# A change to a kernel

A Trainium2 kernel in raw Bass. Each change is traced through the code before it is run; then its result is given, and at the end why.

## The inputs

From the reference program:

~~~python
D_MODEL = 2048
BATCH = 1
SEQ = 256
DEPTH = 1
HEAD_DIM = 128
ROPE_THETA = 10000.0
NORM_EPS = 1e-6
Q_BLOCK = 128
NEG_INF = -1e30
TINY = 1e-30
NSA_HEADS = 8
NSA_KV_GROUPS = 2
NSA_HPG = NSA_HEADS // NSA_KV_GROUPS
CMP_BLOCK = 32
CMP_STRIDE = 16
CMP_HIDDEN = 256
SEL_BLOCK = 64
SEL_TOPK = 16
SEL_Q_CHUNK = 32
FORCED_SCORE = 1e4
WINDOW = 512
FOX_HEADS = 8
PEER_HEADS = 8
PEER_N_KEYS = 128
PEER_N_EXPERTS = PEER_N_KEYS * PEER_N_KEYS
PEER_KEY_DIM = 256
PEER_HALF = PEER_KEY_DIM // 2
PEER_TOPK = 16
PEER_TOKEN_CHUNK = 128
NSA_Q_W = NSA_HEADS * HEAD_DIM
NSA_KV_W = NSA_KV_GROUPS * HEAD_DIM
NSA_GATE_W = 3 * NSA_HEADS
FOX_W = FOX_HEADS * HEAD_DIM
IN_WIDTHS = (NSA_Q_W, NSA_KV_W, NSA_KV_W, NSA_KV_W, NSA_KV_W, NSA_KV_W, NSA_KV_W, NSA_GATE_W, FOX_W, FOX_W, FOX_W, FOX_HEADS, D_MODEL, D_MODEL)
IN_TOTAL = sum(IN_WIDTHS)
kernel_name = 'nsa_fox_peer_hybrid_block'
_drawn_inputs = setup_inputs
def setup_inputs(seed: int = 0) -> dict:
    key = jax.random.key(seed)
    ks = jax.random.split(key, 24)
    f32 = jnp.float32
    def nrm(k, shape, scale):
        return jax.random.normal(k, shape, f32) * scale
    return {
        'x': nrm(ks[0], (BATCH, SEQ, D_MODEL), 1.0),
        'norm_mix_gain': 1.0 + nrm(ks[1], (DEPTH, D_MODEL), 0.05),
        'w_in': nrm(ks[2], (DEPTH, D_MODEL, IN_TOTAL), D_MODEL ** -0.5),
        'nsa_gate_bias': nrm(ks[3], (DEPTH, NSA_GATE_W), 0.1),
        'fox_forget_bias': 3.0 + nrm(ks[4], (DEPTH, FOX_HEADS), 0.5),
        'merge_gate_bias': nrm(ks[5], (DEPTH, 2 * D_MODEL), 0.1),
        'k_cmp_pos': nrm(ks[6], (DEPTH, CMP_BLOCK, HEAD_DIM), 0.1),
        'k_cmp_w1': nrm(ks[7], (DEPTH, CMP_BLOCK * HEAD_DIM, CMP_HIDDEN), (CMP_BLOCK * HEAD_DIM) ** -0.5),
        'k_cmp_w2': nrm(ks[8], (DEPTH, CMP_HIDDEN, HEAD_DIM), CMP_HIDDEN ** -0.5),
        'v_cmp_pos': nrm(ks[9], (DEPTH, CMP_BLOCK, HEAD_DIM), 0.1),
        'v_cmp_w1': nrm(ks[10], (DEPTH, CMP_BLOCK * HEAD_DIM, CMP_HIDDEN), (CMP_BLOCK * HEAD_DIM) ** -0.5),
        'v_cmp_w2': nrm(ks[11], (DEPTH, CMP_HIDDEN, HEAD_DIM), CMP_HIDDEN ** -0.5),
        'w_up_nsa': nrm(ks[12], (DEPTH, NSA_Q_W, D_MODEL), NSA_Q_W ** -0.5),
        'w_up_fox': nrm(ks[13], (DEPTH, FOX_W, D_MODEL), FOX_W ** -0.5),
        'w_out': nrm(ks[14], (DEPTH, D_MODEL, D_MODEL), D_MODEL ** -0.5),
        'norm_ffn_gain': 1.0 + nrm(ks[15], (DEPTH, D_MODEL), 0.05),
        'peer_w_query': nrm(ks[16], (DEPTH, D_MODEL, PEER_HEADS * PEER_KEY_DIM), D_MODEL ** -0.5),
        'peer_sub_keys_1': nrm(ks[17], (DEPTH, PEER_HEADS, PEER_N_KEYS, PEER_HALF), PEER_HALF ** -0.5),
        'peer_sub_keys_2': nrm(ks[18], (DEPTH, PEER_HEADS, PEER_N_KEYS, PEER_HALF), PEER_HALF ** -0.5),
        'peer_expert_down': nrm(ks[19], (DEPTH, PEER_N_EXPERTS, D_MODEL), D_MODEL ** -0.5),
        'peer_expert_up': nrm(ks[20], (DEPTH, PEER_N_EXPERTS, D_MODEL), 0.5),
        'norm_final_gain': 1.0 + nrm(ks[21], (D_MODEL,), 0.05),
    }
def setup_inputs(seed=0):
    import zlib
    import numpy as np
    out = dict(_drawn_inputs(seed))
    spreads = {}
    factors = {'nsa_gate_bias': 2.92, 'k_cmp_pos': 4.273}
    for name, (base, spread) in spreads.items():
        noise = np.random.default_rng([zlib.crc32(name.encode()), seed]).standard_normal(out[name].shape)
        drawn = base * np.exp(spread * noise) if base else spread * noise
        out[name] = jnp.asarray(drawn.astype(out[name].dtype))
    for name, factor in factors.items():
        out[name] = (out[name] * factor).astype(out[name].dtype)
    return out
~~~

## The kernel

This version passes the check below. Parts that the changes do not touch are left out, as marked.

~~~python
from contextlib import ExitStack
import numpy as np
import concourse.bass as bass
from concourse import mybir
F32 = mybir.dt.float32
F32R = mybir.dt.float32r
U32 = mybir.dt.uint32
ALU = mybir.AluOpType
ACT = mybir.ActivationFunctionType
AX_X = mybir.AxisListType.X
P = 128
SEQ = 256
D = 2048
HALVES = SEQ // P
HD = 128
ROT = HD // 2
KC = D // P
NSA_H, GROUPS, HPG = 8, 2, 4
FOX_H = 8
CMP_STRIDE, CMP_BLOCK, CMP_HID = 16, 32, 256
NCMP = SEQ // CMP_STRIDE - CMP_BLOCK // CMP_STRIDE + 1
CMP_ROWS = 32
SCALE = float(HD) ** -0.5
# ... lines 24 to 27 left out
PEER_H, NKEYS, TOPK = 8, 128, 16
SLOTS = PEER_H * TOPK
LOWEST = -3.0e38
# ... lines 31 to 35 left out
    at = 0
# ... lines 37 to 73 left out
KPP = 4
GATES0, UPS0, OUT0, QRY0, NBLK = 11, 19, 23, 27, 31
# ... lines 76 to 82 left out
GS = 8
GPH = SLOTS // GS
RING = 8
LATE_H = 4
DENSE = (SLOTS, LATE_H * TOPK)
LATE = SLOTS - DENSE[1]
# ... lines 89 to 94 stand in the diff
LATE_EARLY = (1, 3, 5, 7, 9, 11, 13, 15)
LATE_C0 = 17
LATE_TWICE = 12
LATE_A = 32
# ... lines 99 to 103 left out
def build(nc, x, norm_mix_gain, w_in, nsa_gate_bias, fox_forget_bias, merge_gate_bias, k_cmp_pos, k_cmp_w1,
          k_cmp_w2, v_cmp_pos, v_cmp_w1, v_cmp_w2, w_up_nsa, w_up_fox, w_out, norm_ffn_gain, peer_w_query,
          peer_sub_keys_1, peer_sub_keys_2, peer_expert_down, peer_expert_up, norm_final_gain, consts, out):
    with ExitStack() as ctx:
        def sem(name):
            return ctx.enter_context(nc.semaphore(name))
        base = -(-nc.sbuf_base // 512) * 512
        def at(name, shape, kb, dt=F32):
            n = int(np.prod(shape[1:])) * 4
            assert base + kb * 1024 + n <= nc.sbuf_usable_end, name
            return nc.alloc_sbuf_tensor_at(name, shape, dt, offset=int(base + kb * 1024))
# ... lines 115 to 134 left out
        ident = const("ident")
# ... lines 136 to 146 left out
        ffn_row = at("ffn_row", [P, D], 122)
# ... lines 148 to 160 left out
        xn = at("xn", [P, HALVES, D], 162)
# ... lines 162 to 172 left out
        sq = at("sq", [P, HALVES, D], 106)
        down_rows = [at(f"down_rows{r}", [P, D], 42 + 8 * r if r < 4 else 8 * r - 22) for r in range(RING)]
        onehot = [at(f"onehot{half}", [P, PEER_H, TOPK, TOPK], kb) for half, kb in enumerate((114, 178))]
# ... lines 176 to 180 left out
        top = at("top", [P, HALVES, PEER_H, TOPK], 200)
        pos = at("pos", [P, HALVES, PEER_H, TOPK], 201, U32)
        gw = [at(f"gw{half}", [P, PEER_H, TOPK], kb) for half, kb in enumerate((202.5, 202))]
        eidx = at("eidx", [P, HALVES, SLOTS], 203, U32)
# ... lines 185 to 190 stand in the diff
        wT = at("wT", [P, P], 4.5)
        W = at("W", [P, HALVES, NKEYS, P], 10)
        oh = at("oh", [P, 2, 2, BT, NKEYS], 186)
        U_AT = (154, 162, 194, 138)
        u_raw = [at(f"u_raw{r}", [P, D], kb) for r, kb in enumerate(U_AT)]
        u_lo = [at(f"u_lo{r}", [P, D], kb, F32R) for r, kb in enumerate(U_AT)]
        u_hi = at("u_hi", [P, 2, D], 178, F32R)
        c_hi = at("c_hi", [P, 2, HALVES, P], 204, F32R)
        c_lo = [at("c_lo0", [P, HALVES, P], 206, F32R), at("c_lo1", [P, HALVES, P], 202.5, F32R)]
        late_rows = [at(f"late_rows{r}", [P, D], kb) for r, kb in enumerate(LATE_AT)]
        key12 = at("key12", [P, 2, SLOTS], 5)
        eidf = at("eidf", [P, SLOTS], 6)
# ... lines 203 to 234 left out
        psum = ctx.enter_context(nc.psum_tensor("psum", [P, 8, 512], F32))
# ... lines 236 to 294 left out
        lo_done = sem("lo_done")
        piece_used = sem("piece_used")
# ... lines 297 to 315 left out
        ks_ps = sem("ks_ps")
        topk_read = sem("topk_read")
        soft_in = sem("soft_in")
        soft_exp = sem("soft_exp")
        eidx_done = sem("eidx_done")
        xres_in = sem("xres_in")
        late_in = [sem(f"late_in{r}") for r in range(len(LATE_AT))]
# ... lines 323 to 328 stand in the diff
        num_ps = sem("num_ps")
        numT_done = sem("numT_done")
        inner_done = sem("inner_done")
        tanh_done = sem("tanh_done")
# ... lines 333 to 366 left out
        SCORE_BANKS = ((2, 3, 6, 7), (4, 5, 6, 7))
        def uses(b):
            return b + 1 + 2 * (1 if not isinstance(b, int) or b > CMP_AFTER else 0)
        def kT_of(kind, h):
            return qkfT[:, FOX_H + h, :] if kind == "fox" else kswT[:, ("sel", "win").index(kind), h // HPG, :]
        def q_of(kind, h):
            return qkfT[:, h, :] if kind == "fox" else qnT[:, h, :]
        def v_of(kind, h, kb):
            if kind == "fox":
                return vf[:, kb, h * HD:(h + 1) * HD]
            return kvsw[:, kb, ("sel", "win").index(kind), GROUPS + h // HPG, :]
        def head_slot(kind, h):
            return h if kind == "fox" else FOX_H + h
        def o_place(hs):
# ... lines 381 to 386 stand in the diff
        late_step = late_step[:2 * LATE]
        assert len(late_step) == 2 * LATE
        late_slot, late_turn, late_before = [], [], []
        last_op = {}
        for j, i in enumerate(late_step):
# ... lines 392 to 401 left out
        def _(sp):
            sp.dma_start(x_in[:, 0, :], x_v[:, 0, :]).then_inc(x_loaded[0], 16)
            sp.dma_start(x_in[:, 1, :], x_v[:, 1, :]).then_inc(x_loaded[1], 16)
            for dst, src in ((rows[0:32, 0, :], merge_gate_bias[0].rearrange("(c p) -> c p", p=P)),
# ... lines 406 to 408 left out
                sp.dma_start(dst, src).then_inc(setup_loaded, 16)
            def load(b, src, first=False):
                for p in range(PIECES):
                    if not first:
                        sp.wait_ge(lo_done, 4 * (b - 1) + p + 1)
                    sp.dma_start(raw[:, p], src(p)).then_inc(raw_loaded[p], 16)
            def w_in_piece(col):
                return lambda p: w_in_v[:, KPP * p:KPP * p + KPP, col]
            for b in range(GATES0):
                col = W_IN_COL[b]
                if b == CMP_AFTER + 1:
                    for kv, w1 in enumerate((k_cmp_w1, v_cmp_w1)):
                        w1_v = w1[0].rearrange("(r d) h -> d r h", d=HD)
                        for p in range(PIECES):
                            if kv == 0:
                                sp.wait_ge(lo_done, 4 * (b - 1) + p + 1)
                            else:
                                sp.wait_ge(cmp_used, p + 1)
                            sp.dma_start(raw[:, p].rearrange("p k n -> p (k n)").rearrange("p (r h) -> p r h", h=CMP_HID),
                                         w1_v[:, 8 * p:8 * p + 8, :]).then_inc(raw_loaded[p], 16)
                    for p in range(PIECES):
                        sp.wait_ge(cmp_used, PIECES + p + 1)
                        sp.dma_start(raw[:, p], w_in_piece(slice(col, col + 512))(p)).then_inc(raw_loaded[p], 16)
                else:
                    load(b, w_in_piece(slice(col, col + 512)), first=b == 0)
            with sp.Fori(0, UPS0 - GATES0) as i:
# ... lines 435 to 438 left out
            sp.wait_ge(o_hi_done, 16)
            sp.dma_start(xres[:], x_v).then_inc(xres_loaded, 16)
# ... lines 441 to 443 left out
            for c in range(4):
                cs = slice(512 * c, 512 * c + 512)
                load(QRY0 + c, lambda p: w_q_v[:, KPP * p:KPP * p + KPP, cs])
            up_v = peer_expert_up[0].rearrange("(c p) d -> p c d", p=P)
# ... lines 448 to 454 stand in the diff
                    sp.wait_ge(chunk_used, i - 3)
                sp.dma_start(u_raw[i % 4][:], up_v[:, i, :]).then_inc(u_loaded[i % 4], 16)
            sp.wait_ge(late_used, 2 * LATE)
            sp.dma_start(final_row[:], norm_final_gain.unsqueeze(0).partition_broadcast(P)).then_inc(row_loaded, 16)
            for half in range(HALVES):
                for q, cs in enumerate(OUT_COLS):
                    sp.wait_ge(y_done, 2 * half + q + 1)
                    sp.dma_start(out_v[:, half, cs], xn[:, half, cs]).then_inc(stored, 16)
            sp.wait_ge(stored, 2 * 16 * HALVES)
        @block.tensor
        def _(pe):
            def mm(*a, **k):
                return nc.tensor.matmul(*a, skip_group_check=True, **k)
# ... lines 468 to 472 left out
            nc.tensor.transpose(psum[:, 7, 64:128], rows[:, 1, :], ident[0:64, 0:64]).then_inc(cols_ps, 1)
# ... lines 474 to 483 left out
            def nat_piece(hi, lo, p, banks, n=512, kpp=KPP, w0=0):
                for k in range(kpp):
                    kk = kpp * p + k
                    for half in range(HALVES):
# ... lines 488 to 491 left out
                        last = mm(o, act_lo[:, kk, t], hi[:, k, :], start=False, stop=kk == KC - 1)
                return last
            def tr_piece(hi, lo, ahi, alo, k0, bank, nk):
                for k in range(KPP):
                    kk = k0 + k
                    for c in range(4):
# ... lines 498 to 502 left out
                        last = mm(o, lo[:, k, cs], ahi[:, kk, :], start=False, stop=kk == nk - 1)
                return last
            def weight_block(b, par, kind, before=None, behind=None):
                bank = (2 if kind in ("nat", "tr") else 4) * par
                for p in range(PIECES):
                    if before:
                        before(p)
                    pe.wait_ge(lo_done, b * 4 + (p + 1))
# ... lines 511 to 513 left out
                    if kind in ("nat", "out"):
                        last = nat_piece(hi, lo, p, [psum[:, bank, :], psum[:, bank + 1, :]])
                    elif kind in ("tr", "qry"):
                        last = tr_piece(hi, lo, act_hi, act_lo, KPP * p, bank, KC)
                    else:
                        fox = p // 2
                        last = tr_piece(hi, lo, o_hi[:, 8 * fox:8 * fox + 8], o_lo[:, 8 * fox:8 * fox + 8],
                                        KPP * (p % 2), bank + 2 * fox, 2 * KPP)
                    last.then_inc(piece_used, 1)
# ... lines 523 to 529 left out
            def after(b):
                if b == 1:
# ... lines 532 to 534 left out
                    for k in range(KC):
                        mm(o, gf_hi[:, k, :], act_hi[:, k, :], start=k == 0, stop=False)
                        mm(o, gf_hi[:, k, :], act_lo[:, k, :], start=False, stop=False)
                        last = mm(o, gf_lo[:, k, :], act_hi[:, k, :], start=False, stop=k == KC - 1)
# ... lines 539 to 545 left out
                if b == 4:
# ... lines 547 to 553 left out
                    for kv in range(2):
                        for p in range(PIECES):
                            pe.wait_ge(raw_loaded[p], 16 * (CMP_AFTER + 2 + kv))
                            w1 = raw[:, p].rearrange("p k n -> p (k n)").rearrange("p (r h) -> p r h", h=CMP_HID)
                            for r in range(8):
                                at_ = CMP_ROWS * (r % 4)
                                last = mm(psum[at_:at_ + CMP_ROWS, 6 + kv, 0:CMP_HID], flat[:, kv, 8 * p + r, :], w1[:, r, :],
                                          start=p == 0 and r < 4, stop=p == PIECES - 1 and r >= 4)
                            last.then_inc(cmp_used, 1)
                if b == 5:
                    pe.wait_ge(hidp_done, 1)
                    for kv in range(2):
                        last = mm(psum[0:GROUPS * NCMP, 6 + kv, CMP_HID:2 * CMP_HID],
# ... lines 567 to 623 left out
                if b == 10:
# ... lines 625 to 627 left out
                    for half in range(HALVES):
                        for h in range(NSA_H):
                            last = mm(psum[:, 7, (half * NSA_H + h) * 16:(half * NSA_H + h) * 16 + NCMP],
# ... lines 631 to 640 left out
            def score(u):
# ... lines 642 to 648 left out
                for half in range(HALVES):
                    n = P * (half + 1)
                    o = S[:, P * half:P * half + n]
                    last = mm(o, q[:, half * P:(half + 1) * P], k[:, 0:n], start=True, stop=kind != "fox")
                    if kind == "fox":
                        last = mm(o, aug[:, h, half * P:(half + 1) * P], abT[:, 1, 0:n], start=False, stop=True)
# ... lines 655 to 729 left out
            def key_scores(half, pair):
                for j in range(4 * pair, 4 * pair + 4):
                    last = mm(psum[:, SCORE_BANKS[half][pair], (j % 4) * NKEYS:(j % 4 + 1) * NKEYS],
                              qT[:, j, half * P:(half + 1) * P], keysT[:, j, :], start=True, stop=True)
                return last
            def scores_behind(c):
                def behind(p):
                    if p == 0:
                        pe.wait_ge(actA, QRY0 + c - 8)
                        pe.wait_ge(dveA, QRY0 + c - 8)
                        key_scores(0, c - 1).then_inc(ks_ps, 1)
                return behind
            for c in range(4):
                pe.wait_ge(dveA, QRY0 + c - 9)
                if c >= 2:
                    pe.wait_ge(actA, QRY0 + c - 9)
                weight_block(QRY0 + c, (QRY0 + c) % 2, "qry", before=beside_norm(xn, KC) if c == 0 else None,
                             behind=scores_behind(c) if c > 0 else None)
# ... lines 748 to 762 stand in the diff
            def numbers_T_twice():
                pe.wait_ge(num_done, 2)
                pe.wait_ge(numT_done, 1)
                for a in range(2):
                    for l in range(2):
                        ins = mm(psum[a * PAIRS:(a + 1) * PAIRS, 0, l * P:(l + 1) * P], key12[:, l, 0:DENSE[1]], ident,
                                 start=True, stop=True)
                ins.then_inc(num_ps, 1)
            def weights_T_twice():
                pe.wait_ge(w_done, 2)
                pe.wait_ge(wT_done, 1)
                for a in range(2):
                    ins = mm(psum[a * PAIRS:(a + 1) * PAIRS, 1, 0:P], gw[1].rearrange("p h s -> p (h s)")[:, 0:DENSE[1]], ident,
                             start=True, stop=True)
                ins.then_inc(w_ps, 1)
            def spread(b):
# ... lines 779 to 782 left out
                for q in range(BT):
                    ins = mm(psum[:, 2 + b % 2, q * P:(q + 1) * P], oh[:, 0, b % 2, q, :], oh[:, 1, b % 2, q, :],
                             start=True, stop=True)
                ins.then_inc(W_ps, 1)
            def spread_pairs(b):
                bank, par = 2 * (b % 2), b % 2
                pe.wait_ge(W_out, NB + (b - 1 if b >= 2 else 0))
                for _ in range(IDLE):
                    mm(psum[:, bank, 0:P], W[:, 1, 0, :], W[:, 1, 0, :], start=True, stop=True)
                pe.wait_ge(oh_ready, NB + b + 1)
                for q in range(BT):
                    for a in range(2):
                        rows_ = slice(a * PAIRS, (a + 1) * PAIRS)
# ... lines 796 to 803 stand in the diff
                    pe.wait_ge(topk_read, 5)
                    for c in range(4):
                        last = mm(psum[:, 4 + c, :], ident, xres[:, 0, 512 * c:512 * c + 512], start=True, stop=False)
                    last.then_inc(xres_in, 1)
                spread(b)
            weights_T_twice()
            pe.wait_ge(numT_done, 2)
# ... lines 811 to 815 left out
            def up_chunk(i, q, first=False, end=False):
                pe.wait_ge(u_lo_done, i + 1)
                pe.wait_ge(c_lo_done, i + 1)
                for half in range(HALVES):
                    hi, lo = c_hi[:, q % 2, 1 - half, :], c_lo[q % 2][:, 1 - half, :]
                    for c in range(4):
# ... lines 822 to 824 left out
                        last = mm(o, lo, u_hi[:, q % 2, n], start=False, stop=end)
                    last.then_inc(half_summed if half == 0 else chunk_used, 1)
# ... lines 827 to 834 left out
        def _(pool):
            n = [0]
            def seq(ins):
                ins.then_inc(pool_seq, 1)
                n[0] += 1
            def rope(x1, x2, cos, sin, t1, t2, done, count):
                tt = nc.gpsimd.tensor_tensor
# ... lines 842 to 849 left out
                tt(x2, x2, t1, ALU.add).then_inc(done, 1)
# ... lines 851 to 854 left out
            def ld(dst, src):
                pool.dma_start(dst, src).then_inc(late_loaded, 16)
# ... lines 857 to 882 left out
            def gather(rows, table, half, slot, landed):
                nc.gpsimd.indirect_dma_start(rows[:], None, table, bass.IndirectOffsetOnAxis(
                    ap=eidx[:, half, slot:slot + 1], axis=0)).then_inc(landed, 16)
            for t in range(NG * GS):
# ... lines 887 to 899 stand in the diff
                    pool.wait_ge(chunk_used, i - 1)
                nc.gpsimd.tensor_tensor(c_lo[i % 2][:], W[:, :, i, :], f32(c_hi[:, i % 2]), ALU.subtract).then_inc(c_lo_done, 1)
            def late_gather(j):
                r = late_slot[j]
                if late_before[j] is not None:
                    pool.wait_ge(late_used, late_before[j] + 1)
                elif LATE_FREE[r] == 0:
# ... lines 907 to 909 left out
                gather(late_rows[r], (peer_expert_down if j < LATE else peer_expert_up)[0], 1, DENSE[1] + j % LATE,
# ... lines 911 to 922 left out
        def _(act):
            A = nc.scalar.activation
            n = [0]
            def seq(ins):
                ins.then_inc(act_seq, 1)
                n[0] += 1
# ... lines 929 to 931 left out
            def norm_stats(src, junk, i, half):
                seq(A(junk[:, half, :], src[:, half, :], ACT.Square, accum_out=ss[:, i:i + 1]))
                act.wait_ge(act_seq, n[0])
                A(rms[:, i:i + 1], ss[:, i:i + 1], ACT.Sqrt, bias=eps[:, 0:1], scale=1.0 / D).then_inc(squares, 1)
            def split_x(n0, gain, q):
                for k in range(4 * q, 4 * q + 4):
                    act.wait_ge(xT_ps, n0 + k + 1)
                    A(act_hi[:, k, :], psum[:, X_BANKS[n0 > 0][k % 4], 0:SEQ], ACT.Copy,
                      scale=cols[:, gain + k:gain + k + 1]).then_inc(act_hi_done, 1)
# ... lines 941 to 944 left out
            def hi_piece(b, p):
                act.wait_ge(raw_loaded[p], uses(b) * 16)
                if not (isinstance(b, int) and b == 0 and p < 2):
                    act.wait_ge(piece_used, b * 4 + (p - 1))
                nc.scalar.copy(w_hi[:, p % 2], raw[:, p]).then_inc(hi_done, 1)
            act.wait_ge(half_sum, 1)
            act.wait_ge(act_seq, n[0])
            A(rms[:, 0:HALVES], ss[:, 0:HALVES], ACT.Sqrt, bias=eps[:, 0:1], scale=1.0 / D).then_inc(squares, 1)
            act.wait_ge(cols_ps, 1)
            nc.scalar.copy(cols[:], psum[:, 7, 0:P]).then_inc(cols_done, 1)
            hi_piece(0, 0)
            act.wait_ge(cols_done, 1)
            def evac(b):
                act.wait_ge(piece_used, 4 * (b + 1))
                bank = psum[:, bank_of(b), :]
                two = bank.rearrange("p (c t) -> p c t", t=SEQ)
                if b < 2:
                    dst = qn[:, 0, 4 * b:4 * b + 4, :].rearrange("p h d -> p (h d)")
                elif b == 2:
                    dst, bank = kvcT[:, 0], two
                elif b < 5:
                    dst = kvsw[:, 0, b - 3].rearrange("p h d -> p (h d)")
                elif b < 9:
                    dst, bank = qkfT[:, 4 * (b - 5):4 * (b - 5) + 2, :], two
                elif b < 11:
                    dst = vf[:, 0, 512 * (b - 9):512 * (b - 9) + 512]
                else:
                    c = b - QRY0
                    dst, bank = qT[:, 4 * c:4 * c + 2, :], psum[:, 4 * (b % 2), :].rearrange("p (c t) -> p c t", t=SEQ)
                nc.scalar.copy(dst, bank).then_inc(actA, 1)
# ... lines 975 to 1109 left out
            def part_squares(c):
                act.wait_ge(dveA, OUT0 + c - 7)
                for half in range(HALVES):
                    ins = A(xn[:, half, 512 * c:512 * c + 512], xres[:, half, 512 * c:512 * c + 512], ACT.Square,
                            accum_out=ss4[:, half, c:c + 1])
# ... lines 1115 to 1125 left out
            A(rms[:, HALVES:2 * HALVES], ss[:, HALVES:2 * HALVES], ACT.Sqrt, bias=eps[:, 0:1],
              scale=1.0 / D).then_inc(squares, 1)
# ... lines 1128 to 1146 left out
            def final_stats(half):
                i = 2 * HALVES + half
                if half == 0:
                    act.wait_ge(half_summed, NKEYS)
                    src = psum[:, 4:8, :].rearrange("p k n -> p (k n)")
                else:
                    act.wait_ge(x2_done, 1)
                    src = xres[:, 1, :]
                seq(A(xn[:, half, :], src, ACT.Square, accum_out=ss[:, i:i + 1]))
                act.wait_ge(act_seq, n[0])
                A(rms[:, i:i + 1], ss[:, i:i + 1], ACT.Sqrt, bias=eps[:, 0:1], scale=1.0 / D).then_inc(squares, 1)
            def soft_pairs(pairs):
                for k in pairs:
                    half, h = k // 4, 2 * (k % 4)
                    soft_exp_of(k + 1, half, h, h + 2)
            def numbers_out():
                act.wait_ge(num_ps, 1)
                nc.scalar.copy(numT[:, 0].rearrange("p l t -> p (l t)"), psum[:, 0, 0:2 * P]).then_inc(numT_done, 1)
            def numbers_out_pairs():
# ... lines 1166 to 1170 left out
                ins.then_inc(numT_done, 1)
            def weights_out():
                act.wait_ge(w_ps, 1)
                nc.scalar.copy(wT[:], psum[:, 1, 0:P]).then_inc(wT_done, 1)
# ... lines 1175 to 1181 left out
            def gelu_tanh_of(half):
                act.wait_ge(inner_done, half + 1)
                hs = slice(0, DENSE[half] // TOPK)
                A(pabf[:, 1, hs], pabf[:, 0, hs], ACT.Tanh, scale=GELU_C0).then_inc(tanh_done, 1)
            def late_tanh(turn):
                act.wait_ge(inner_done, HALVES + turn)
                A(late_g[:, 1], late_g[:, 0], ACT.Tanh, scale=GELU_C0).then_inc(tanh_done, 1)
            dists = [0]
            def one_hots_0(b):
# ... lines 1191 to 1193 left out
                for q in range(BT):
                    for l in range(2):
                        if l == 0 or q >= DVE_ROWS:
                            A(oh[:, l, par, q, :], iota128[:], ACT.Abs, bias=numT[:, 0, 1 - l, BT * b + q:BT * b + q + 1],
                              scale=-1.0).then_inc(dist_done, 1)
# ... lines 1199 to 1201 left out
                A(oh[:, 1, par, DVE_ROWS:], oh[:, 1, par, DVE_ROWS:], ACT.Relu, bias=1.0, scale=-1.0).then_inc(rows_done, 1)
                act.wait_ge(rows_done, b + 1)
                for q in range(DVE_ROWS, BT):
                    ins = A(oh[:, 1, par, q, :], oh[:, 1, par, q, :], ACT.Copy, scale=wT[:, BT * b + q:BT * b + q + 1])
                ins.then_inc(oh2_ready, 1)
            def spread_out(b):
                act.wait_ge(W_ps, b + 1)
                nc.scalar.copy(W[:, 1, :, BT * b:BT * b + BT].rearrange("p i t -> p t i"),
                               psum[:, 2 + b % 2, :].rearrange("p (t i) -> p t i", i=NKEYS)).then_inc(W_out, 1)
            def spread_pairs_out(b):
                act.wait_ge(W_ps, NB + b + 1)
                bank = 2 * (b % 2)
                for a in range(2):
                    t = a * PAIRS + BT * b
# ... lines 1216 to 1224 stand in the diff
                act.wait_ge(u_loaded[i % 4], 16 * (i // 4 + 1))
                if i == 1:
                    act.wait_ge(W_ps, NB + NB1)
                if i >= 2:
                    act.wait_ge(chunk_used, i - 1)
                nc.scalar.copy(u_hi[:, i % 2, :], u_raw[i % 4][:]).then_inc(u_hi_done, 1)
            act.wait_ge(ks_ps, 5)
# ... lines 1232 to 1246 left out
            def c_high(i):
                if i >= 2:
                    act.wait_ge(chunk_used, i - 1)
                nc.scalar.copy(c_hi[:, i % 2], W[:, :, i, :]).then_inc(c_hi_done, 1)
# ... lines 1251 to 1269 left out
        def _(dve):
            V = nc.vector
            tt, ts, stt = V.tensor_tensor, V.tensor_scalar, V.scalar_tensor_tensor
            n = [0]
            def seq(ins):
                ins.then_inc(dve_seq, 1)
                n[0] += 1
# ... lines 1277 to 1282 left out
            V.memset(eps, EPS).then_inc(const_done, 1)
# ... lines 1284 to 1298 left out
            V.tensor_tensor_reduce(out=sq[:, 1, :], in0=x_in[:, 1, :], in1=x_in[:, 1, :], scale=1.0, scalar=0.0,
                                   op0=ALU.mult, op1=ALU.add, accum_out=ss[:, 1:2]).then_inc(half_sum, 1)
# ... lines 1301 to 1308 left out
            def evac(b):
# ... lines 1310 to 1312 left out
                if b < 2:
                    dst = qn[:, 1, 4 * b:4 * b + 4, :].rearrange("p h d -> p (h d)")
                elif b == 2:
                    dst, bank = kvcT[:, 1], two
                elif b < 5:
                    dst = kvsw[:, 1, b - 3].rearrange("p h d -> p (h d)")
                elif b < 9:
                    dst, bank = qkfT[:, 4 * (b - 5) + 2:4 * (b - 5) + 4, :], two
                elif b < 11:
                    dst = vf[:, 1, 512 * (b - 9):512 * (b - 9) + 512]
# ... lines 1323 to 1331 left out
                else:
                    c = b - QRY0
                    dst, bank = qT[:, 4 * c + 2:4 * c + 4, :], two
# ... lines 1335 to 1489 left out
            def up_out(c):
# ... lines 1491 to 1494 left out
                for x_, o in ((0, up_a), (1, up_b)):
                    ps = psum[:, bank + 2 * x_:bank + 2 * x_ + 2, :].rearrange("p k t -> p (k t)")
                    g = gateT[:, 16 * x_ + 4 * c:16 * x_ + 4 * c + 4, :].rearrange("p k t -> p (k t)")
                    last = stt(o[:].rearrange("p k t -> p (k t)"), g, 1.0, ps, ALU.add, ALU.mult)
# ... lines 1499 to 1530 left out
            def top_lists(half, h):
# ... lines 1532 to 1536 left out
                if h % 2 == 1 and (half == 0 or h == PEER_H - 1):
                    V.sem_inc(topk_read, 1)
# ... lines 1539 to 1545 left out
            def topk_end(half, h0, h1):
# ... lines 1547 to 1550 left out
                tt(g, top[:, half, hs], top[:, half, hs, 0:1].to_broadcast([P, nh, TOPK]), ALU.subtract).then_inc(soft_in, 1)
# ... lines 1552 to 1574 left out
                V.tensor_copy(eidx[:, half, ks], eidf[:, ks]).then_inc(eidx_done, 1)
                if h1 == PEER_H:
                    V.sem_inc(num_done, 1)
            def topk_weights(count, half, h0, h1):
                hs = slice(h0, h1)
                g = gw[half][:, hs]
                dve.wait_ge(soft_exp, count)
                seq(V.tensor_reduce(wsum[:, 0, hs], g, AX_X, ALU.add))
                settle()
                seq(V.reciprocal(wsum[:, 1, hs], wsum[:, 0, hs]))
                settle()
                seq(tt(g, g, wsum[:, 1, hs].unsqueeze(2).to_broadcast([P, h1 - h0, TOPK]), ALU.mult))
                settle()
# ... lines 1588 to 1590 left out
            V.tensor_reduce(ss[:, HALVES:2 * HALVES], ss4[:], AX_X, ALU.add).then_inc(ms_done, 1)
            inverse_rms(HALVES, 2)
            scale_rows(xn, xres, HALVES, 0)
            scale_rows(xn, xres, HALVES, 1)
            lo_x(KC, FFN_G, 0)
            scale_rows(xn, xres, HALVES, 2)
            lo_piece(QRY0, 1)
            lo_x(KC, FFN_G, 1)
            scale_rows(xn, xres, HALVES, 3)
# ... lines 1600 to 1614 stand in the diff
            lo_piece(QRY0, 3)
            with_gain(0)
            for c in (1, 2):
                b = QRY0 + c
# ... lines 1619 to 1629 left out
                dve.wait_ge(ks_ps, c)
                top_lists(0, 2 * c - 2)
                lo_piece(b, 3)
                top_lists(0, 2 * c - 1)
# ... lines 1634 to 1645 stand in the diff
                seq(tt(g1, a, a, ALU.mult))
                settle()
                seq(ts(g2, g1, GELU_C1, 1.0, ALU.mult, ALU.add))
                settle()
                tt(g1, g2, a, ALU.mult).then_inc(inner_done, 1)
            def gelu_outer(turn, a, g, g1, g2, done):
                dve.wait_ge(tanh_done, turn)
                seq(stt(g1, g2, 1.0, a, ALU.add, ALU.mult))
# ... lines 1654 to 1660 stand in the diff
                gelu_outer(half + 1, a, gw[half].rearrange("p h s -> p (h s)")[:, 0:DENSE[half]], g1, g2, w_done)
            def one_hots_0(b):
                if b >= 2:
                    dve.wait_ge(W_ps, b - 1)
# ... lines 1665 to 1678 left out
            def u_low(i):
                dve.wait_ge(u_hi_done, i + 1)
                tt(u_lo[i % 4][:], u_raw[i % 4][:], f32(u_hi[:, i % 2, :]), ALU.subtract).then_inc(u_lo_done, 1)
            def late_dot(j):
                r = late_slot[j]
                dve.wait_ge(late_in[r], 16 * late_turn[j])
                row_dot(late_rows[r], 1, late_dots[:, j:j + 1]).then_inc(late_used, 1)
            def late_add(j):
                r, slot = late_slot[j], DENSE[1] + j - LATE
# ... lines 1688 to 1690 left out
                stt(xres[:, 1, :], late_rows[r][:], w, xres[:, 1, :], ALU.mult, ALU.add).then_inc(late_used, 1)
# ... lines 1692 to 1694 left out
            def late_weights(turn, lo, hi):
                g = gw[1].rearrange("p h s -> p (h s)")[:, DENSE[1] + lo:DENSE[1] + hi]
                gelu_outer(HALVES + turn, late_dots[:, lo:hi], g, late_g[:, 0], late_g[:, 1], w_done)
                dve.wait_ge(w_done, HALVES + turn)
# ... lines 1699 to 1711 left out
            def residual():
                dve.wait_ge(chunk_used, NKEYS)
                tt(xres[:, 1, :], psum[:, 0:4, :].rearrange("p k n -> p (k n)"), xres[:, 1, :], ALU.add).then_inc(x2_done, 1)
            def final(half):
                dve.wait_ge(squares, 3 + half)
                i = 2 * HALVES + half
                seq(V.reciprocal(rstd[:, i:i + 1], rms[:, i:i + 1]))
# ... lines 1719 to 1721 left out
                for cs in OUT_COLS:
                    stt(xn[:, half, cs], x2[:, cs], rstd[:, i:i + 1], final_row[:, cs], ALU.mult, ALU.mult).then_inc(y_done, 1)
            def between(G):
                if G < 2:
                    k, part = 1, G + 1
                else:
# ... lines 1728 to 1733 stand in the diff
                elif part == 1:
# ... lines 1735 to 1751 stand in the diff
                            one_hots_0(b)
                if G < SPREAD_G + 4:
                    between(G)
                if G == SLOTS // GS - 1:
                    weights(0)
                if G == NG - 4:
                    topk_weights(8, 1, 6, 8)
                if G == NG - 2:
                    u_low(0)
            weights(1)
            dve.wait_ge(numT_done, 2)
# ... lines 1763 to 1795 left out
~~~

## The check

Each version is built for the chip and then run in the instruction-level simulator with its race detector on. The run must end, and the outputs must be finite and agree with the reference within bounds. A version can fail by a data race, a semaphore race, a deadlock, NaN or inf, wrong values, a read of memory that it has not written, or a refusal by the build. The simulator fills memory that was never written with NaN and refuses most reads of bytes that still belong to an earlier tile.

## Change 1, to the kernel above

~~~diff
--- before.py
+++ after.py
@@ -89,6 +89,13 @@
 NG = (DENSE[0] + DENSE[1]) // GS
 SPREAD_G = SLOTS // GS
 NUM1_AT = 16
+PE_SLOTS = tuple(range(9, 106, 4))
+DIAG_BEHIND = 7
+PE_RING = 3
+ROUNDS = 4
+WARM = 6
+SCORES_1_AT = 57
+NUM0_AT = 73
 DVE_ROWS = 1
 LATE_AT = (10, 74, 18, 82, 0)
 LATE_FREE = (16, 16, 32, 32, 0)
@@ -185,6 +192,10 @@
         pab = at("pab", [P, 2, PEER_H, TOPK], 204, U32)
         pabf = at("pabf", [P, 2, PEER_H, TOPK], 205)
         indf = at("indf", [P, PEER_H, 2, TOPK], 206)
+        rT = at("rT", [P, ROUNDS, 4, P], 74)
+        xT = at("xT", [P, KC, P], 82)
+        pe_rows = [at(f"pe_rows{r}", [P, D], kb) for r, kb in enumerate((90, 98, 130))]
+        diag = at("diag", [P, P], 194)
         numT = at("numT", [P, HALVES, 2, P], 0.5)
         dots = at("dots", [P, HALVES, SLOTS], 2.5)
         iota128 = at("iota128", [P, NKEYS], 3.5)
@@ -323,6 +334,13 @@
         late_used = sem("late_used")
         down_in = [sem(f"down_in{r}") for r in range(RING)]
         down_used = sem("down_used")
+        gained = sem("gained")
+        pe_in = [sem(f"pe_in{r}") for r in range(PE_RING)]
+        rT_ps = sem("rT_ps")
+        rT_done = sem("rT_done")
+        rT_used = sem("rT_used")
+        dot_ps = sem("dot_ps")
+        diag_done = sem("diag_done")
         gelu_in = sem("gelu_in")
         gelu_tanh = sem("gelu_tanh")
         num_done = sem("num_done")
@@ -381,6 +399,9 @@
             return NSA_H + hs if hs < FOX_H else hs - FOX_H
         def last_unit(hs):
             return hs if hs < FOX_H else FOX_H + 2 * (hs - FOX_H) + 1
+        ring_slots = [t for t in range(NG * GS) if t not in PE_SLOTS]
+        def ring_at(t):
+            return ring_slots.index(t) if t < NG * GS else len(ring_slots) + t - NG * GS
         late_step = list(LATE_EARLY)
         for i in range(LATE_C0, NKEYS):
             late_step += [i, i] if (i - LATE_C0) % LATE_TWICE == LATE_TWICE - 1 else [i]
@@ -448,7 +469,7 @@
             sp.wait_ge(eidx_done, 8)
             for i in range(NKEYS):
                 if i == 1:
-                    sp.wait_ge(down_used, SLOTS)
+                    sp.wait_ge(down_used, SLOTS - len(PE_SLOTS))
                 if i == 3:
                     sp.wait_ge(xres_in, 1)
                 if i >= 4:
@@ -748,15 +769,55 @@
             pe.wait_ge(actA, NBLK - 8)
             pe.wait_ge(dveA, NBLK - 8)
             key_scores(0, 3).then_inc(ks_ps, 1)
-            pe.wait_ge(topk_read, 4)
-            for pair in range(4):
-                last = key_scores(1, pair)
-            last.then_inc(ks_ps, 1)
+            def key_scores_1():
+                pe.wait_ge(topk_read, 4)
+                for pair in range(4):
+                    last = key_scores(1, pair)
+                last.then_inc(ks_ps, 1)
+            def turn(src, k0, r):
+                if r >= 2:
+                    pe.wait_ge(rT_done, r - 1)
+                for k in range(4):
+                    ins = nc.tensor.transpose(psum[:, r % 2, k * P:(k + 1) * P], src[:, (k0 + k) * P:(k0 + k + 1) * P], ident)
+                ins.then_inc(rT_ps, 1)
+            def products(n_, q):
+                r = 4 + 4 * n_ + q
+                pe.wait_ge(rT_done, r + 1)
+                if q == 0 and n_ >= 2:
+                    pe.wait_ge(diag_done, n_ - 1)
+                for k in range(4):
+                    last = mm(psum[:, 2 + n_ % 2, 0:P], rT[:, r % ROUNDS, k, :], xT[:, 4 * q + k, :],
+                              start=q == 0 and k == 0, stop=q == 3 and k == 3)
+                last.then_inc(rT_used, 1)
+                if q == 3:
+                    pe.wait_ge(rT_used, 4 * n_ + 4)
+                    pe.sem_inc(dot_ps, 1)
             def numbers_T():
                 pe.wait_ge(num_done, 1)
                 for l in range(2):
                     ins = nc.tensor.transpose(psum[:, 0, l * P:(l + 1) * P], key12[:, l, :], ident)
                 ins.then_inc(num_ps, 1)
+            pe.wait_ge(gained, 1)
+            for q in range(4):
+                turn(xn[:, 0], 4 * q, q)
+            for n_, t in enumerate(PE_SLOTS):
+                if t == SCORES_1_AT:
+                    key_scores_1()
+                if t == NUM0_AT:
+                    numbers_T()
+                    pe.wait_ge(numT_done, 1)
+                pe.wait_ge(pe_in[n_ % PE_RING], 16 * (n_ // PE_RING + 1))
+                r0 = 4 + 4 * n_
+                turn(pe_rows[n_ % PE_RING], 0, r0)
+                turn(pe_rows[n_ % PE_RING], 4, r0 + 1)
+                products(n_, 0)
+                turn(pe_rows[n_ % PE_RING], 8, r0 + 2)
+                products(n_, 1)
+                turn(pe_rows[n_ % PE_RING], 12, r0 + 3)
+                products(n_, 2)
+                products(n_, 3)
+                for _ in range(WARM):
+                    mm(psum[:, 0, 0:P], ident, ident, start=True, stop=True)
             def weights_T():
                 pe.wait_ge(w_done, 1)
                 nc.tensor.transpose(psum[:, 1, 0:P], gw[0].rearrange("p h s -> p (h s)"), ident).then_inc(w_ps, 1)
@@ -796,8 +857,8 @@
                         ins = mm(psum[:, bank + a, q * P:(q + 1) * P], oh[rows_, 0, par, q, :], oh[rows_, 1, par, q, :],
                                  start=True, stop=True)
                 ins.then_inc(W_ps, 1)
-            numbers_T()
             weights_T()
+            pe.wait_ge(diag_done, len(PE_SLOTS))
             for b in range(NB):
                 if b == NUM1_AT:
                     numbers_T_twice()
@@ -887,13 +948,20 @@
                 half, slot = t // SLOTS, t % SLOTS
                 if slot % (2 * TOPK) == 0:
                     pool.wait_ge(eidx_done, t // (2 * TOPK) + 1)
-                if t >= RING:
-                    pool.wait_ge(down_used, t - RING + 1)
-                elif t < 4:
-                    pool.wait_ge(lo_done, 4 * (NBLK - 1) + t + 1)
+                if t in PE_SLOTS:
+                    n_ = PE_SLOTS.index(t)
+                    if n_ >= PE_RING:
+                        pool.wait_ge(rT_ps, 4 + 4 * (n_ - PE_RING + 1))
+                    gather(pe_rows[n_ % PE_RING], peer_expert_down[0], half, slot, pe_in[n_ % PE_RING])
+                    continue
+                d = ring_at(t)
+                if d >= RING:
+                    pool.wait_ge(down_used, d - RING + 1)
+                elif d < 4:
+                    pool.wait_ge(lo_done, 4 * (NBLK - 1) + d + 1)
                 else:
                     pool.wait_ge(piece_used, 4 * NBLK)
-                gather(down_rows[t % RING], peer_expert_down[0], half, slot, down_in[t % RING])
+                gather(down_rows[d % RING], peer_expert_down[0], half, slot, down_in[d % RING])
             def c_low(i):
                 pool.wait_ge(c_hi_done, i + 1)
                 if i >= 2:
@@ -1216,9 +1284,26 @@
                     ins = nc.scalar.copy(W[:, 0, :, t:t + BT].rearrange("p i t -> p t i"),
                                          psum[:, bank + a, :].rearrange("p (t i) -> p t i", i=NKEYS))
                 ins.then_inc(W_out, 1)
-            soft_pairs(range(0, 4))
-            numbers_out()
-            soft_pairs(range(4, 6))
+            def row_out(r):
+                act.wait_ge(rT_ps, r + 1)
+                if r >= 4 + ROUNDS:
+                    act.wait_ge(rT_used, r - 4 - ROUNDS + 1)
+                dst = xT[:, 4 * r:4 * r + 4, :] if r < 4 else rT[:, r % ROUNDS]
+                nc.scalar.copy(dst.rearrange("p k t -> p (k t)"), psum[:, r % 2, :]).then_inc(rT_done, 1)
+            act.wait_ge(piece_used, 4 * NBLK)
+            soft_pairs([0])
+            for r in range(4):
+                row_out(r)
+            soft_at = {1: 1, 2: 4, 3: 7, 4: 10, 5: 13}
+            for n_, t in enumerate(PE_SLOTS):
+                for k in [k for k in soft_at if GS * soft_at[k] + GS <= t]:
+                    soft_pairs([k])
+                    del soft_at[k]
+                if t == NUM0_AT:
+                    numbers_out()
+                for q in range(4):
+                    row_out(4 + 4 * n_ + q)
+            soft_pairs(sorted(soft_at))
             gelu_tanh_of(0)
             weights_out()
             def u_high(i):
@@ -1600,15 +1685,23 @@
             def with_gain(half):
                 dve.wait_ge(fin_loaded, 32)
                 dve.wait_ge(xT_ps, 2 * KC)
-                seq(tt(xn[:, half, :], xn[:, half, :], ffn_row[:], ALU.mult))
+                tt(xn[:, half, :], xn[:, half, :], ffn_row[:], ALU.mult).then_inc(gained, 1)
             def row_dot(rows, half, out):
                 return V.tensor_tensor_reduce(out=rows[:], in0=rows[:], in1=xn[:, half, :], scale=1.0, scalar=0.0,
                                               op0=ALU.mult, op1=ALU.add, accum_out=out)
-            def dot(G, s):
-                t = G * GS + s
-                dve.wait_ge(down_in[s], G * 16 + 16)
-                half, slot = t // SLOTS, t % SLOTS
-                row_dot(down_rows[s], half, dots[:, half, slot:slot + 1]).then_inc(down_used, 1)
+            def dot(t):
+                d, half, slot = ring_at(t), t // SLOTS, t % SLOTS
+                dve.wait_ge(down_in[d % RING], d // RING * 16 + 16)
+                if d == 0:
+                    dve.wait_ge(gained, 2)
+                row_dot(down_rows[d % RING], half, dots[:, half, slot:slot + 1]).then_inc(down_used, 1)
+            def diag_dot(n_):
+                slot = PE_SLOTS[n_]
+                dve.wait_ge(dot_ps, n_ + 1)
+                if n_:
+                    dve.wait_ge(diag_done, n_)
+                V.tensor_tensor_reduce(out=diag[:], in0=psum[:, 2 + n_ % 2, 0:P], in1=ident, scale=1.0, scalar=0.0,
+                                       op0=ALU.mult, op1=ALU.add, accum_out=dots[:, 0, slot:slot + 1]).then_inc(diag_done, 1)
             lo_x(KC, FFN_G, 2)
             lo_piece(QRY0, 2)
             lo_x(KC, FFN_G, 3)
@@ -1634,12 +1727,12 @@
             lo_piece(NBLK - 1, 0)
             evac(NBLK - 2)
             lo_piece(NBLK - 1, 1)
-            dot(0, 0)
+            dot(0)
             lo_piece(NBLK - 1, 2)
-            dot(0, 1)
+            dot(1)
             lo_piece(NBLK - 1, 3)
-            dot(0, 2)
-            dot(0, 3)
+            dot(2)
+            dot(3)
             evac(NBLK - 1)
             topk_weights(1, 0, 0, 2)
             def gelu_inner(a, g1, g2):
@@ -1654,7 +1747,8 @@
                 settle()
                 stt(g, g1, 0.5, g, ALU.mult, ALU.mult).then_inc(done, 1)
             def weights(half):
-                dve.wait_ge(down_used, SLOTS * half + DENSE[half])
+                dve.wait_ge(down_used, SLOTS * half + DENSE[half] - len(PE_SLOTS))
+                dve.wait_ge(diag_done, len(PE_SLOTS))
                 g1, g2 = (pabf[:, l].rearrange("p h s -> p (h s)")[:, 0:DENSE[half]] for l in range(2))
                 a = dots[:, half, 0:DENSE[half]]
                 gelu_inner(a, g1, g2)
@@ -1728,6 +1822,7 @@
                     k, part = ((G - 2) // 3 + 2, (G - 2) % 3) if G < 8 else ((G - 8) // 3 + 4, (G - 8) % 3)
                 half, h = k // 4, 2 * (k % 4)
                 if part == 0:
+                    topk_weights(k, (k - 1) // 4, 2 * ((k - 1) % 4), 2 * ((k - 1) % 4) + 2)
                     dve.wait_ge(ks_ps, 4 if half == 0 else 5)
                     top_lists(half, h)
                     top_lists(half, h + 1)
@@ -1735,17 +1830,17 @@
                     top_sums(half, h)
                     top_sums(half, h + 1)
                 else:
-                    if k == 7:
-                        topk_weights(k, half, h - 2, h)
                     topk_end(half, h, h + 2)
-                    if k < 6:
-                        topk_weights(k + 1, half, h, h + 2)
             for G in range(NG):
                 for q in range(4 if G == 0 else 0, GS):
                     if G == SPREAD_G and q == 2:
                         dve.wait_ge(numT_done, 1)
                         dve.wait_ge(wT_done, 1)
-                    dot(G, q)
+                    t = GS * G + q
+                    if t not in PE_SLOTS:
+                        dot(t)
+                    if t - DIAG_BEHIND in PE_SLOTS:
+                        diag_dot(PE_SLOTS.index(t - DIAG_BEHIND))
                     if G >= SPREAD_G:
                         t, n_ = GS * (G - SPREAD_G) + q - 2, GS * (NG - SPREAD_G) - 8
                         for b in range(min(NB, NB * max(t, 0) // n_), min(NB, NB * max(t + 1, 0) // n_)):
~~~

### Trace

1. Inventory, in diff order.
- Constants: 25 `PE_SLOTS` (9, 13, ..., 105), `PE_RING` 3, `ROUNDS` 4.
- Tiles: `rT` 74-82 KB, `xT` 82-90, `pe_rows` 90-98, 98-106 and 130-138, `diag` 194-194.5.
- Semaphores: `gained`, three `pe_in`, `rT_ps`, `rT_done`, `rT_used`, `dot_ps`, `diag_done`.
- `ring_at` renumbers the remaining slots; the SP wait becomes `SLOTS - len(PE_SLOTS)`.
- PE: `turn` in banks 0 and 1, `products` in banks 2 and 3, warm matmuls in bank 0; `key_scores_1` and `numbers_T` move into the loop, and a `diag_done` wait precedes the spread.
- Pool: split gathers.
- ACT: `row_out`, with the softmax pairs distributed.
- DVE: `gained`, `dot(t)`, `diag_dot`, new counts in `weights`, and `topk_weights` moved to part 0.

2. Space. `down_rows` fill 10-74 KB. The new tiles start at 74 and avoid `onehot0` (114-122) and `ffn_row` (122-130). `W` spans 10-138, so `W[:, 1]` (74-138) covers `rT`, `xT` and `pe_rows`. Can `spread_out` overwrite them too soon? PE waits `pe.wait_ge(diag_done, len(PE_SLOTS))` before any `spread`, and ACT writes only after `W_ps`. All 25 products are read by then, so this overlap is ordered.

3. Earlier owners of those bytes. ACT waits `piece_used, 4 * NBLK` before its first `row_out`. Pool passes the same wait at d = 4, ahead of slot 9. The allocations of 74-106, 130-138 and 194-200 before this phase are left out, so no overlap can be claimed there. Later, `u_raw[2]` at 194 loads after `down_used` 103. That count comes from dot(127), behind the last `diag_dot` at t = 112 on the strictly FIFO vector queue.

4. Ring counts. Slots 0-8 give d = 0-8, slot 10 gives d = 9, and slot 127 gives d = 102. Pool's `down_used, d - RING + 1` and DVE's `d // RING * 16 + 16` use the same d. `weights(0)` waits for 128 - 25 = 103 and `weights(1)` for 192 - 25 = 167, which are the exact numbers of ring dots. The SP wait of 103 still covers every half-0 read of `xn` by DVE. In the added lines PE reads `xn[:, 0]` only in the first four turns, which the diagonal chain follows.

5. Rounds. r = 0 and 1 write banks 0 and 1; r = 2 waits `rT_done` 1. For n_ = 0, r = 4-7 fill the four `rT` slots. At r = 8 ACT waits `rT_used` 1, which is the product that consumed r = 4. At the last, r = 103, it waits 96, the product of r = 99. `products` waits `rT_done, r + 1`, so `xT` from rounds 0-3 exists too. The order turn, turn, product, turn, product never needs a product from further ahead: no cycle.

6. `pe_rows` reuse. For n_ = 3 Pool waits `rT_ps` 8: rounds 0-7, hence row 0 fully transposed. For n_ = 24 it waits 92, which ends row 21. `pe_in` targets are 16, 16, 16, then 32, with one gather outstanding per semaphore, so partial increments of two DMAs cannot mix.

7. Bank 2 and 3 contents. Half-0 scores of pairs 0 and 1 lie there, and the first product carries no `topk_read` wait. Could it erase them? DVE calls `top_lists(0, 0)` to `(0, 3)` before `dot(0)`. Pool's slot 8 waits `down_used` 1, slot 9 is issued after it, and PE waits `pe_in[0]`. That chain orders the erase behind the reads. From n_ = 2, `diag_done, n_ - 1` protects each bank from its reader.

8. Banks 0 and 1. The last query block ends there; PE waits `actA` and `dveA` at `NBLK - 8` before `key_scores(0, 3)`, so it is evacuated. The warm matmuls follow `products(n_, 3)`, which waited for the final `row_out`; ACT is not reading bank 0. `numbers_T` is followed by `pe.wait_ge(numT_done, 1)`, so no later turn meets ACT's copy. Collisions are excluded here.

9. Arithmetic. `rT` holds [feature, token] and `xT` the same, so the product's diagonal is each token's row dot x. The sixteen matmuls of one n_ form one group: `start` at q = 0, k = 0 and `stop` at the end. In between, matmuls go to other banks. DVE takes one PSUM input and `ident` from SBUF, which the Trainium skill's PSUM page allows. `dot_ps` is a bare increment, but `pe.wait_ge(rT_used, 4 * n_ + 4)` first proves the matmuls complete.

10. `gained`. `dot(0)` waits for 2. The call `with_gain(1)` is not printed; the only unprinted non-definition lines between `with_gain(0)` and `dot(0)` are in the query loop. All printed code later lacks it and half 1 needs it, so it most likely sits there.

11. Deadlock across the moved waits. `key_scores_1` at slot 57 needs `topk_read` 4, given after G = 5, t at most 47. DVE needs `ks_ps` 5 after G = 8, whose diagonals reach only slot 61. `numbers_T` at 73 needs `num_done`, given at G = 7. All of them advance.

12. Softmax. ACT runs pairs 1-4 at slots 17, 41, 65 and 89; `soft_in` arrives at G = 1, 4, 7, 10, or t = 15, 39, 63, 87. Pair 5 follows the loop. DVE asks `soft_exp` 2 at G = 2, 3 at G = 5, 4 at G = 8, 5 at G = 11, 6 at G = 14. Each lies behind its ACT place. `topk_weights(7)` moves from G = 19 to G = 17, while ACT's pair 6 is in left-out lines. DVE has issued one-hots for b below 8 by then; a later ACT place would block, but no printed line shows that.

13. `key12` is rewritten by half 1 at G = 10, while `numbers_T` now reads it at slot 73. The guarding wait is in left-out lines. The old program also ran `numbers_T` after `ks_ps` 5, so it too needed a guard there. With such a guard, PE reaches 73 without G = 10: no cycle.

14. Weighing. No printed line leads to a fault. The riskiest new access is the product write into banks 2 and 3, closed by `pool.wait_ge(down_used, d - RING + 1)` at slot 8 before slot 9 is gathered. The remaining doubts are unseen owners at 130 and 194 KB and ACT's place for pair 6. The forecast is a pass.

Verdict before the run: it passes the check (chance of passing: 70 in 100).

### Result

The version passed the check. It also gave the right result on a Trainium2 chip.

## Why change 1 passed

A near version failed with a data race:

~~~text
RaceCondition: Single-core race (core 0)
WRITE(diag_121) without proper synchronization with prior op WRITE(diag_121) which is DVE instruction #583, but this WRITE is only synchronized with DVE instructions through #579.
Prior Instruction I-12103 : DVE TENSOR_TENSOR_REDUCE wait:S[dot_ps]>=1 out=[dt.float32@diag_121_set:[[128, 128], [1, 128]], dt.float32@dots_123_set+9:[[256, 128], [1, 1]]] in=[dt.float32@psum_set+1024:[[4096, 128], [1, 128]], dt.float32@ct_49_set:[[1140, 128], [1, 128]], 0, 1] isa_opcode=174 verify=True op_name=TENSOR_TENSOR_REDUCE rd1_en=True subdim=0 shape=CustomDveShape.TTSS imm2=0.0 row=1 perf_max=0 stateful=False 
[cut]
~~~

From that version to this one (the hunks that bear on the fault; 6 others are left out):

~~~diff
--- before.py
+++ after.py
@@ -1695,4 +1699,6 @@
                 slot = PE_SLOTS[n_]
                 dve.wait_ge(dot_ps, n_ + 1)
+                if n_:
+                    dve.wait_ge(diag_done, n_)
                 V.tensor_tensor_reduce(out=diag[:], in0=psum[:, 2 + n_ % 2, 0:P], in1=ident, scale=1.0, scalar=0.0,
                                        op0=ALU.mult, op1=ALU.add, accum_out=dots[:, 0, slot:slot + 1]).then_inc(diag_done, 1)
~~~

The weak place is `diag`: one tile that all 25 `diag_dot` calls write as an unused elementwise output, while the wanted sum goes to its own column of `dots`. Nothing reads `diag`, so no consumer's wait orders two of these writes. `dot_ps` reports only that the product is ready. The bank guard on PE, `pe.wait_ge(diag_done, n_ - 1)`, begins at `n_ >= 2` and trails by two uses, so it leaves consecutive calls open.

The line that closes it is `dve.wait_ge(diag_done, n_)` under `if n_:`. Before call n_ it demands all n_ earlier completions, and each is posted by the reduce itself, so it cannot block.

The near version lacks that line. Its message names a WRITE of `diag` against the prior WRITE by DVE #583, synchronized only through #579. The prior instruction waits `S[dot_ps]>=1` and writes `dots` at +9, which is slot 9, n_ = 0; the second is likely n_ = 1. The deciding rule is the message's: program order on the vector engine does not order two writes for the checker. The Trainium skill's Vector page says the same only of a read after a write.

Harm on a chip from the near version is not run; the overwritten bytes are never read.

The trace in hindsight. The forecast was right. The deciding risk was nevertheless not examined: no step asks about successive writes of `diag`, and step 14 ranks the bank 2 and 3 products as riskiest.

Step 3 closes the reuse of 194 KB soundly: it has the wait for `down_used` 103, and dot(127), which posts that count, is behind the last `diag_dot` on the "strictly FIFO vector queue". Another closer is `dve.wait_ge(diag_done, len(PE_SLOTS))` in `weights(0)` at G = 15, ahead of the `eidx_done` count of 8 at G = 19 that the SP loop awaits.

Steps 3, 10, 12 and 13 rested partly on left-out lines. Step 13 needed them less than it says: at t = 80, before the `between` call of G = 10, `diag_dot` for slot 73 waits for `dot_ps` 17, which PE posts only after `numbers_T` and its wait for `numT_done` 1, so printed lines already order the rewrite that the step places at G = 10. The pass settles for the simulator that `gained` reaches 2, that pair 6 does not block, and that no earlier owner or `key12` rewrite races.

To carry over. When a repeated vector reduce sends its unwanted elementwise result to one shared scratch tile, check that a completion wait separates consecutive writes, even though nothing reads the tile and one engine issues them all.
